# A change to a kernel

A Trainium2 kernel in Tile for eight cores. Each change is traced through the code before it is run; then its result is given, and at the end why.

## The inputs

From the reference program:

~~~python
D_MODEL = 1024
BATCH = 1
SEQ = 256
DEPTH = 1
DEC_BATCH = 1
DEC_SEQ = 2048
PAST_LEN = 128
GRID_W = 64
WIN_ROWS = 8
WIN_COLS = 16
NA_HEADS = 8
NA_HEAD_DIM = D_MODEL // 16
NA_WIDTH = NA_HEADS * NA_HEAD_DIM
F_GROUPS = 8
F_GROUP_DIM = D_MODEL // 16
F_WIDTH = F_GROUPS * F_GROUP_DIM
MIX_WIDTH = NA_WIDTH + F_WIDTH
IN_WIDTH = 4 * NA_WIDTH + 2 * F_WIDTH
Q_BLOCK_COLS = 16
N_COL_BLOCKS = GRID_W // Q_BLOCK_COLS
K_SLAB_COLS = 2 * Q_BLOCK_COLS
RMS_EPS = 1e-6
NEG_INF = -1e30
kernel_name = 'hybrid_na_fourier_encoder'
_drawn_inputs = setup_float32
def setup_float32(seed: int = 0) -> dict:
    key = jax.random.key(0)
    ks = jax.random.split(key, 12)
    f32 = jnp.float32
    nrm = lambda k, shp: jax.random.normal(k, shp, f32)
    return {
        'x_prompt': nrm(ks[0], (BATCH, SEQ, D_MODEL)),
        'x_sample': nrm(ks[1], (DEC_BATCH, DEC_SEQ, D_MODEL)),
        'w_in': nrm(ks[2], (DEPTH, D_MODEL, IN_WIDTH)) * D_MODEL ** -0.5,
        'rpb': nrm(ks[3], (DEPTH, NA_HEADS, 2 * WIN_ROWS - 1, 2 * WIN_COLS - 1)) * 0.5,
        'w_fourier': nrm(ks[4], (DEPTH, F_WIDTH, F_WIDTH)) * F_WIDTH ** -0.5,
        'b_fourier': nrm(ks[5], (DEPTH, F_WIDTH)) * 0.01,
        'g_pre': 1.0 + 0.1 * nrm(ks[6], (DEPTH, D_MODEL)),
        'g_na': 1.0 + 0.1 * nrm(ks[7], (DEPTH, NA_WIDTH)),
        'g_f': 1.0 + 0.1 * nrm(ks[8], (DEPTH, F_WIDTH)),
        'w_out': nrm(ks[9], (DEPTH, MIX_WIDTH, D_MODEL)) * MIX_WIDTH ** -0.5,
        'g_post': 1.0 + 0.1 * nrm(ks[10], (DEPTH, D_MODEL)),
    }
def setup_float32(seed=0):
    import zlib
    import numpy as np
    out = dict(_drawn_inputs(seed))
    spreads = {}
    factors = {'b_fourier': 7.811}
    for name, (base, spread) in spreads.items():
        noise = np.random.default_rng([zlib.crc32(name.encode()), seed]).standard_normal(out[name].shape)
        drawn = base * np.exp(spread * noise) if base else spread * noise
        out[name] = __import__('jax').numpy.asarray(drawn.astype(out[name].dtype))
    for name, factor in factors.items():
        out[name] = (out[name] * factor).astype(out[name].dtype)
    return out
def setup_inputs():
    return {k: jnp.asarray(v).astype(jnp.bfloat16) for k, v in setup_float32(0).items()}
~~~

## The kernel

This version passes the check below. Parts that the changes do not touch are left out, as marked.

~~~python
import contextlib
import numpy as np
import ml_dtypes
from concourse import mybir
import concourse.bass as bass
from concourse.libnrt import get_dma_mask_from_physical, logical_to_physical_core_id
BF = mybir.dt.bfloat16
F32 = mybir.dt.float32
ALU = mybir.AluOpType
ACTF = mybir.ActivationFunctionType
EPS = 1e-6
BIG = 1e30
NWARM = 14
SW, SWP = 64, 128
NPA, NPP = 23 * SW, 7 * SWP
def input_shard_spec():
    c = ("core_a", "core_b", "hbm")
    return {
        "x_prompt": (None, c, None),
        "x_sample": (None, c, None),
        "rpb": (None, c, None, None),
    }
def phys_of(arm, r):
    lg = arm.logical - arm.logical % 8 + r
    return logical_to_physical_core_id(lg, 0, trn_type="TRN2")
def bf(a):
    return np.ascontiguousarray(a).astype(ml_dtypes.bfloat16)
def make_consts():
    c = np.arange(64)
    ang = 2 * np.pi * np.outer(c, c) / 64
    C, S = np.cos(ang), np.sin(ang)
# ... lines 32 to 50 left out
    n1p = np.arange(128)[:, None]
    n1s = (s_ // 16 * 16 + s_ % 4 * 4 + s_ // 4 % 4)[:, None]
    G = np.zeros((128, 18, 2, 128))
    for n2 in range(18):
# ... lines 55 to 98 left out
    r = np.arange(128)
    mm = np.concatenate([r[:, None] % w == r[None, :] % w for w in (32, 64)], 1).astype(np.float32)
    return bf(np.eye(128)), bf(small), bf(G.reshape(128, 18 * 2 * 128)), mm, bf(ka.reshape(64, -1)), bf(qa.reshape(64, -1))
def kernel(tc, ins, outs):
# ... lines 103 to 111 left out
    NS = small_np.shape[1]
# ... lines 113 to 115 left out
    padd = nc.dram_tensor("padd", [16 * (NPA + 1)], BF)
    paddP = nc.dram_tensor("paddP", [64 * (NPP + 1)], BF)
    ET = mybir.EngineType
    BQ, BK, BV, BZA, BU, BZF = 0, 512, 1024, 1536, 2048, 2560
    V, S, P, T = nc.vector, nc.scalar, nc.gpsimd, nc.tensor
    with contextlib.ExitStack() as st:
        pool = st.enter_context(tc.sbuf_pool(name="sb", bufs=1))
        wpool = st.enter_context(tc.sbuf_pool(name="wp", bufs=1))
        rot = st.enter_context(tc.sbuf_pool(name="rot", bufs=2))
        rot3 = st.enter_context(tc.sbuf_pool(name="rot3", bufs=3))
        pj_pool = st.enter_context(tc.psum_pool(name="pj", bufs=3))
        qk_pool = st.enter_context(tc.psum_pool(name="qk", bufs=2))
        py_pool = st.enter_context(tc.psum_pool(name="py", bufs=3))
        pj = lambda: pj_pool.tile([128, 512], F32, name="pj")
        py = lambda: py_pool.tile([128, 512], F32, name="py")
        nbank = [0]
        def bank():
            nbank[0] += 1
            return (pj, qk)[nbank[0] // 2 % 2]()
        qk = lambda: qk_pool.tile([128, 512], F32, name="qk")
        st.enter_context(tc.manual_schedule(engines={ET.PE, ET.Activation, ET.DVE, ET.Pool, ET.SP}))
        def sbt(shape, dt, name):
            return pool.tile(shape, dt, name=name)
# ... lines 139 to 144 left out
        vt = sbt([16, 128], BF, "vt")
        gna = sbt([128, 4], BF, "gna")
        wuk, wqv = (wpool.tile([128, 16, 512], BF, name=n) for n in ("wuk", "wqv"))
        W = {BU: wuk[:, 0:8], BK: wuk[:, 8:16], BQ: wqv[:, 0:8], BV: wqv[:, 8:16]}
        W.update({b_: wpool.tile([128, 8, 512], BF, name=f"w{b_}")[:] for b_ in (BZA, BZF)})
        Gs = wpool.tile([128, 18, 2, 128], BF, name="Gs")
# ... lines 151 to 155 left out
        xrP = sbt([128, 256], BF, "xrP")
        mm_ = sbt([128, 256], F32, "mm_")
        chC, chP, W2, W2l = small[:, 0:64], small[:, 64:320], small[:, 320:384], small[:, 384:448]
        ones = small[:, 448:449]
        hT = sbt([128, 8, 288], BF, "hT")
        src = {t: sbt([128, 4, 288], BF, "s_" + t) for t in "kqv"}
        su, sup = sbt([128, 4, 256], BF, "su"), sbt([128, 4, 32], BF, "sup")
# ... lines 163 to 165 left out
        us = wpool.tile([128, 8, 256], BF, name="us")
        up = sbt([128, 8, 32], BF, "up")
        zs = sbt([128, 8, 288], BF, "zs")
        vecs = sbt([128, 16], F32, "vecs")
        halfg = sbt([128, 8], F32, "halfg")
        nhalf = sbt([128, 1], F32, "nhalf")
        yT = sbt([64, 4, 8, 64], BF, "yT")
# ... lines 173 to 186 left out
        xsc = wpool.tile([128, 3, 1024], BF, name="xsc")
# ... lines 188 to 191 left out
        nc.sync.dma_start(out=idt[:], in_=id_d[:])
        hold = [None]
        def load(out, in_):
            d = nc.sync.dma_start(out=out, in_=in_)
            if hold[0] is not None:
                tc.add_manual_dep(d.ins, hold[0].ins.name, mybir.DependencyInfo(mybir.DependencyClass.Sync, mybir.DependencyReason.DATA), reason="let the exchange go first")
                hold[0] = None
            return d
        def load_w(base, k0=0, k1=8):
            load(W[base][:, k0:k1], w_in.rearrange("(k p) n -> p k n", p=128)[:, k0:k1, base:base + 512])
        load_w(BU, 0, 4)
        nc.sync.dma_start(out=vt[0:8], in_=ins["g_pre"][0].rearrange("(k p) -> k p", p=128))
        nc.sync.dma_start(out=vt[8:12], in_=ins["b_fourier"][0].rearrange("(k p) -> k p", p=128))
        nc.sync.dma_start(out=vt[12:16], in_=ins["g_f"][0].rearrange("(k p) -> k p", p=128))
        load_w(BU, 4, 8)
        load_w(BK)
        nc.sync.dma_start(out=rp[:], in_=ins["rpb"][0].rearrange("a b c -> a (b c)").to_broadcast([64, 465]))
        load_w(BQ)
        nc.sync.dma_start(out=gna[:], in_=ins["g_na"][0].rearrange("(q j) -> q j", j=4))
        V.memset(warm[:], 0.0)
        actw = sbt([128, 1], F32, "actw")
        S.activation(out=actw[:], in_=warm[:, 0:1], func=ACTF.Exp)
        V.memset(nhalf[:], -0.5)
        P.memset(pad[:], 0.0)
        wps = py()
        for i in range(NWARM):
            T.matmul(wps[:], lhsT=warm[:, 0:128], rhs=warm[:], start=True, stop=True)
        def rsqrt(out, ss, n, Pn=128):
            t = rot3.tile([128, 1], F32, name="rs_t")
            V.tensor_scalar(out=t[:Pn], in0=ss, scalar1=1.0 / n, scalar2=EPS, op0=ALU.mult, op1=ALU.add)
            P.tensor_tensor(out=out, in0=t[:Pn], in1=nhalf[:Pn], op=ALU.pow)
        xt = [(xn[:, 0], 128), (xn[:, 1], 128), (xpn[:], 32)]
        ssh = sbt([128, 4], F32, "ssh")
        def rms(i):
            xa, Pn = xt[i]
            S.activation(out=xsc[:Pn, i, 0:512], in_=xa[:, 0:512], func=ACTF.Square, scale=1.0 / 32, accum_out=ssx[:Pn, i:i + 1])
            V.tensor_tensor_reduce(out=xsc[:Pn, i, 512:1024], in0=xa[:, 512:1024], in1=xa[:, 512:1024], scale=1.0 / 1024, scalar=EPS, op0=ALU.mult, op1=ALU.add, accum_out=ssh[:Pn, i:i + 1])
            P.tensor_tensor(out=ssx[:Pn, i:i + 1], in0=ssx[:Pn, i:i + 1], in1=ssh[:Pn, i:i + 1], op=ALU.add)
            P.tensor_tensor(out=inv[:Pn, i:i + 1], in0=ssx[:Pn, i:i + 1], in1=nhalf[:Pn], op=ALU.pow)
        for i in (2, 0, 1):
            rms(i)
        pv = qk()[:].bitcast(BF)
        phs = [pj()[:].bitcast(BF) for _ in range(3)]
        def xscale(i):
            xa, Pn = xt[i]
            V.tensor_scalar(out=xsc[:Pn, i], in0=xa, scalar1=inv[:Pn, i:i + 1], scalar2=None, op0=ALU.mult)
            for k in range(8):
                ph = phs[k // 3]
                o = (k % 3) * 288 + 128 * i
                T.transpose(ph[:, o:o + Pn], xsc[:Pn, i, k * 128:(k + 1) * 128], ident[:Pn, :Pn])
# ... lines 242 to 244 left out
        xscale(1)
        V.tensor_copy(out=vecs[:], in_=pv[:, 0:16])
        for k in range(8):
            pin = phs[k // 3][:, (k % 3) * 288:(k % 3 + 1) * 288]
            if k % 5 in (1, 3):
                S.activation(out=hT[:, k], in_=pin, func=ACTF.Copy, scale=vecs[:, k:k + 1])
            else:
                V.tensor_scalar(out=hT[:, k], in0=pin, scalar1=vecs[:, k:k + 1], scalar2=None, op0=ALU.mult)
        rpv = rp[:].rearrange("p (a b) -> p a b", b=31)
        V.tensor_scalar(out=pad[:, 0:NPA].rearrange("p (a b) -> p a b", b=SW)[:, 4:19, 16:47], in0=rpv, scalar1=-1.0, scalar2=None, op0=ALU.mult)
        V.tensor_scalar(out=pad[:, NPA:].rearrange("p (a b) -> p a b", b=SWP)[:, :, 48:79], in0=rpv[:, 4:11], scalar1=-1.0, scalar2=None, op0=ALU.mult)
        def loads_bias():
            load(padd[:].rearrange("(q n) -> q n", q=16)[:, 0:NPA], pad[0:16, 0:NPA])
            load(paddP[:].rearrange("(q n) -> q n", q=64)[:, 0:NPP], pad[:, NPA:])
            load(small[:], small_d[:])
            load_w(BV)
        def loads_raw():
            rawf = raw[:].rearrange("p a b -> p (a b)")[:, 0:15 * SW + 48]
            for R2 in range(2):
                load(rawf[64 * R2:64 * R2 + 64], bass.AP(padd, (7 - 4 * R2) * SW + 15, [[NPA, 16], [-SW, 4], [1, 15 * SW + 48]]))
            rawPf = rawP[:].rearrange("p a b -> p (a b)")[:, 0:5 * SWP + 64]
            for rr in range(2):
                load(rawPf[64 * rr:64 * rr + 64], bass.AP(paddP, (1 - rr) * SWP + 63, [[NPP, 64], [1, 5 * SWP + 64]]))
        def loads_G():
            load(Gs[:].rearrange("p a b c -> p (a b c)"), G_d[:])
        def loads_aug():
            load(kd[64:128].rearrange("p a b -> p (a b)"), ka_d[:])
            load(q2[64:128].rearrange("p a b -> p (a b)"), qa_d[:])
        def loads_zw():
            load_w(BZF)
            load_w(BZA)
            wfv = ins["w_fourier"][0].rearrange("(R c) n -> R c n", R=8)
            load(wf[:, 0], wfv[:, 2:33:2])
            load(wf[:, 1], wfv[:, 62:30:-2])
            load(wf[:, 2], wfv[:, 1:32:2])
            load(wf[:, 3], wfv[:, 63:32:-2])
            load(wf[15:128:16, 1], wfv[:, 0])
        def loads_out():
            load(wo[:, 4:8], wov[512:1024].rearrange("(k p) n -> p k n", p=128))
            load(wo[:, 0:4], wov[0:512].rearrange("(q j) n -> q j n", j=4))
            load(mm_[:], mm_d[:])
            for n in range(2):
                load(gpost[64 * n:64 * n + 64], ins["g_post"][:, 512 * n:512 * n + 512].to_broadcast([64, 512]))
                for r in range(4):
                    load(xr[64 * n + 16 * r:64 * n + 16 * r + 16], xs.rearrange("(r j c) d -> r c j d", r=4, j=4)[r, :, :, 512 * n:512 * n + 512])
            for g in range(4):
                load(gpostP[32 * g:32 * g + 32], ins["g_post"][:, 256 * g:256 * g + 256].to_broadcast([32, 256]))
                load(xrP[32 * g:32 * g + 32], xp[:, 256 * g:256 * g + 256])
        ev_n = [0]
        def evac(out, in_, scale=None):
            ev_n[0] += 1
            if ev_n[0] % 2:
                if scale is None:
                    V.tensor_copy(out=out, in_=in_)
                else:
                    V.tensor_scalar(out=out, in0=in_, scalar1=scale, scalar2=None, op0=ALU.mult)
            else:
                S.activation(out=out, in_=in_, func=ACTF.Copy, scale=1.0 if scale is None else scale)
        def reuse(name, shape=(128, 8, 512)):
            t = wpool.tile(list(shape), BF, name=name)
            return t[:].rearrange("p a b -> p (a b)")
        shared = [kd[:], qd[:], vd[:], us[:], up[:], fx[:], fxP[:]]
        with tc.collective(replica_groups=G8, shared_outs=shared, sems=7) as cc:
            def send(n, out, in_, pat, **kw):
                inc = cc.remote_dma_broadcast_einops(out, in_, remote_sem=cc.sems[n], rearrange=pat, **kw)
                hold[0] = cc.last_trigger
                cc.wait_inc(cc.sems[n], inc, acquire=[out])
            PAT = "R (S p) j f -> S (j p) R f"
            def proj(t, base, k_outer=False):
                if k_outer:
                    ps = [qk(), qk(), py(), py()]
                    for k in range(8):
                        for j in range(4):
                            T.matmul(ps[j][:, 0:288], lhsT=W[base][:, k, j:512:4], rhs=hT[:, k], start=(k == 0), stop=(k == 7))
                    for j in range(4):
                        evac(su[:, j].rearrange("p (a r b) -> p a b r", a=4, r=4), ps[j][:, 0:256].rearrange("p (a b r) -> p a b r", a=4, r=4))
                    for j in range(4):
                        evac(sup[:, j], ps[j][:, 256:288])
                else:
                    for j in range(4):
                        p = bank()
                        for k in range(8):
                            T.matmul(p[:, 0:288], lhsT=W[base][:, k, j:512:4], rhs=hT[:, k], start=(k == 0), stop=(k == 7))
                        evac(src[t][:, j], p[:, 0:288], -0.125 if t == "q" else None)
            loads_bias()
            loads_raw()
            loads_G()
            loads_aug()
            proj("u", BU, True)
            send(0, us[0:64], su[:], PAT, sizes={"S": 8})
            send(1, up[0:64], sup[:], PAT, sizes={"S": 8})
            P.memset(vd[64:128], 0.0)
            proj("k", BK)
            send(2, kd[0:64], src["k"][:], PAT, sizes={"S": 8})
            proj("q", BQ)
            send(3, qd[0:64], src["q"][:], PAT, sizes={"S": 8})
            P.tensor_copy(out=raw2[:].rearrange("p a t r -> p a r t"), in_=raw[:].rearrange("p (a r) t -> p a r t", r=4)[:, :, :, 0:48])
            proj("v", BV)
            hold[0] = None
            send(4, vd[0:64], src["v"][:], PAT, sizes={"S": 8})
            loads_zw()
            loads_out()
            P.tensor_copy(out=q2[0:64, 16:18].rearrange("p a (s f) -> p (a s) f", f=32), in_=qd[0:64, :, 256:288])
            for j in range(4):
                P.tensor_copy(out=q2[0:64, 4 * j:4 * j + 4].rearrange("p i (s f) -> p (i s) f", f=64), in_=qd[0:64, :, 64 * j:64 * j + 64])
            abyy = reuse("wuk", (128, 16, 512))
            AB = abyy[:, 0:1024].rearrange("p (a b) -> p a b", b=64)
            ABP = sbt([128, 2, 256], BF, "ABP")
            yy = abyy[:, 4096:8192]
            Yt = yy[:, 0:2048].rearrange("p (i n r c) -> p i n r c", i=16, n=16, r=2)
            YT = yy[:, 2048:4096].rearrange("p (a b) -> p a b", b=128)
            usf = us[:].rearrange("p a b -> p (a b)")
            upf = up[:].rearrange("p a b -> p (a b)")
            for g in range(2):
                p = bank()
                for e in range(8):
                    n2 = 8 * g + e
                    T.matmul(p[:, 64 * e:64 * e + 64], lhsT=usf[0:64, n2:2048:16], rhs=chC[0:64], start=True, stop=True)
                evac(AB[:, 8 * g:8 * g + 8], p[:].rearrange("p (a b) -> p a b", a=8))
            p = bank()
            for e in range(2):
                T.matmul(p[:, 256 * e:256 * e + 256], lhsT=upf[0:64, e:256:2], rhs=chP[0:64], start=True, stop=True)
            evac(ABP[:], p[:].rearrange("p (a b) -> p a b", a=2))
            for g in range(4):
                p = bank()
                for e in range(4):
                    n2 = 4 * g + e
                    o = p[:, 128 * e:128 * e + 128]
                    T.matmul(o[:, 0:64], lhsT=Gs[:, n2, 0], rhs=AB[:, n2], start=True, stop=True)
                    T.matmul(o[:, 64:128], lhsT=Gs[:, n2, 1], rhs=AB[:, n2], start=True, stop=True)
                pin = p[:].rearrange("p (n i c) -> p n i c", n=8, i=16)
                o = Yt[:, :, 4 * g:4 * g + 4].rearrange("p i n r c -> p (n r) i c")
                evac(o, pin)
            p = bank()
            o = p[0:64, 0:256]
            A0, B0, mB0 = ABP[:, 0, 0:64], ABP[:, 0, 64:128], ABP[:, 0, 128:192]
            A1, B1, mB1, mA1 = (ABP[:, 1, 64 * i:64 * i + 64] for i in range(4))
            for e, (la, lb) in enumerate(((A1, mB1), (mA1, B1))):
                for i, (l, g_) in enumerate(((A0, Gs[:, 16, 0]), (mB0, Gs[:, 16, 1]), (la, Gs[:, 17, 0]), (lb, Gs[:, 17, 1]))):
                    T.matmul(o[:, 128 * e:128 * e + 128], lhsT=l, rhs=g_, start=(i == 0), stop=(i == 3))
            evac(yfP_src[:], o)
            for g in range(2):
                p = bank()[:].bitcast(BF)
                for i in range(8):
                    T.transpose(p[:, 128 * i:128 * i + 128], Yt[:, 8 * g + i].rearrange("p a b c -> p (a b c)"), ident)
                evac(YT[:, 8 * g:8 * g + 8], p[:].rearrange("p (a b) -> p a b", b=128))
            for g in range(4):
                p = bank()
                ne = 4 if g < 3 else 3
                T.matmul(p[0:64, 0:128 * ne], lhsT=W2, rhs=YT[:, 4 * g:4 * g + ne], start=True, stop=True)
                if g == 3:
                    T.matmul(p[0:64, 384:512], lhsT=W2l, rhs=YT[:, 15], start=True, stop=True)
                evac(yf_src[:, 4 * g:4 * g + 4], p[0:64].rearrange("p (a b) -> p a b", b=128))
            send(5, fx[:].rearrange("p a b -> p (a b)").rearrange("p (a b) -> p a b", b=128), yf_src[:], "R (S j) i f -> S (R i) j f", sizes={"S": 8})
            send(6, fxP[:], yfP_src[:].rearrange("p (S f) -> p S f", S=8), "R (j p) S f -> S (R p) j f", sizes={"j": 4})
        CS = (0, 8, 24, 32)
        def vprompt():
            p = pj()[:].bitcast(BF)
            for a in range(2):
                T.matmul(p[:, 64 * a:64 * a + 64], lhsT=vp[:, 128 * a:128 * a + 128], rhs=ident[:, 0:64], is_transpose=True)
            V.tensor_copy(out=vS[:, 32:34, 0:64], in_=p[:, 0:128].rearrange("p (a b) -> p a b", b=64))
        vsp = {}
        def vs_pe(j):
            p = vsp[j] = pj()[:].bitcast(BF)
            for R in range(8):
                T.matmul(p[:, 64 * R:64 * R + 64], lhsT=vd[:, R, 4 * CS[j]:4 * CS[j] + 128], rhs=ident[:, 0:64], is_transpose=True)
        def vs_ev(j):
            S.activation(out=vS[:, 8 * j:8 * j + 8, 0:64], in_=vsp[j][:, 0:512].rearrange("p (a b) -> p a b", b=64), func=ACTF.Copy)
        rcs = [reuse(n, (128, 16, 512)).rearrange("p (r n) -> p r n", r=8) for n in ("wuk", "wqv")]
        rcP = reuse("us", (128, 8, 256)).rearrange("p (r n) -> p r n", r=8)
        def slot(c, r):
            if c == 4:
                return rcP[:, r]
            return rcs[c // 2][64 * (c % 2):64 * (c % 2) + 64, r]
# ... lines 419 to 427 left out
        with tc.collective(replica_groups=G8, shared_outs=[ya[:], yaP[:], rcP] + rcs, sems=11) as cc:
            def send(n, out, in_, pat, **kw):
                inc = cc.remote_dma_broadcast_einops(out, in_, remote_sem=cc.sems[n], rearrange=pat, **kw)
                cc.wait_inc(cc.sems[n], inc, acquire=[out])
            def gather(c):
                per = 16 if c == 4 else 32
                for arm in tc.SwitchCoreId([ET.Pool], n=128):
                    r = arm.logical % 8
                    me, t = phys_of(arm, r), phys_of(arm, 0)
                    m = get_dma_mask_from_physical(me, t)
                    kw = dict(remote_sem=cc.sems[5 + c], local_sem=cc.sems[10], pid=t % 8, routing_id=arm.pa.rid, dma_engine_mask=m)
                    if c == 4:
                        cc.remote_dma(slot(c, r), mine[c][:], **kw)
                    elif r != 0:
                        for n in range(2):
                            cc.remote_dma(slot(c, r)[:, 512 * n:512 * n + 512], mine[c][64 * n:64 * n + 64], **kw)
                    if c == 3:
                        cc.wait_inc(cc.sems[10], (9 if r else 1) * bin(m).count("1"), acquire_for_writing=[t_[:] for t_ in mine], block_collective=True)
                    if r == 0:
                        cc.wait_inc(cc.sems[5 + c], (4 if c == 4 else 3) * per + 4 * per // 2, acquire=[slot(c, q) for q in range(0 if c == 4 else 1, 8)])
                for arm in tc.SwitchCoreId([ET.SP], n=128):
                    if arm.logical % 8 == 0:
                        if c < 4:
                            for n in range(2):
                                nc.sync.dma_start(out=o1own[c, :, :, 512 * n:512 * n + 512], in_=mine[c][64 * n:64 * n + 64])
                        for r in range(4):
                            if c == 4:
                                nc.sync.dma_start(out=o0[r], in_=rcP[32 * r:32 * r + 32])
                            else:
                                h = 64 * (c % 2) + 16 * r
                                nc.sync.dma_start(out=o1[c, r, :, 1:8], in_=rcs[c // 2][h:h + 16, 1:8])
            tiles = [("p", 0), ("p", 1)] + [("s", j, i) for j in range(4) for i in range(4)]
            NB = 3
            Pt = [sbt([128, 512], BF, f"P{i}") for i in range(NB)]
            state = {}
            def s_qk(i):
                t = tiles[i]
                ps = qk()
                if t[0] == "s":
# ... lines 467 to 470 left out
                    bias = raw2[:, ch0:ch0 + b - a, t0:t0 + 32].rearrange("p a t r -> p a (t r)")
                    T.matmul(ps[:, 0:n], lhsT=q2[:, 4 * j + ii], rhs=kd[:, a:b, 4 * CS[j]:4 * CS[j] + 128], start=True, stop=True)
                    vsl = [8 * j + R for R in range(a, b)]
                    w = 128
                else:
                    n, w = 256, 64
                    bias = rawP[:, 2 - 2 * t[1]:6 - 2 * t[1], 0:64]
                    T.matmul(ps[:, 0:n], lhsT=q2[:, 16 + t[1]], rhs=kd[:, :, 256:288], start=True, stop=True)
                    vsl = [32, 33]
                state[i] = dict(n=n, vsl=vsl, ps=ps, bias=bias, w=w)
            def s_min(i):
                d = state[i]
                n, w, ps, bias = d["n"], d["w"], d["ps"], d["bias"]
                Lt = rot.tile([128, 512], F32, name="Lt")
                mn = rot3.tile([128, 1], F32, name="mn")
                g3 = lambda x: x[:, 0:n].rearrange("p (a b) -> p a b", b=w)
                V.tensor_tensor_reduce(out=g3(Lt), in0=g3(ps), in1=bias, scale=1.0, scalar=3e38, op0=ALU.add, op1=ALU.min, accum_out=mn[:])
                d.update(Lt=Lt, mn=mn)
            def s_exp(i):
                d = state[i]
                n = d["n"]
                rs = rot.tile([128, 1], F32, name="rs")
                S.activation(out=Pt[i % NB][:, 0:n], in_=d["Lt"][:, 0:n], func=ACTF.Exp, bias=d["mn"][:], scale=-1.0, accum_out=rs[:])
                d["rs"] = rs
            def s_norm(i, between):
                d = state[i]
                rr = rot.tile([128, 1], F32, name="rr")
                V.reciprocal(out=rr[:], in_=d["rs"][:])
                between()
                dg = d["dg"] = rot3.tile([128, 128], BF, name="dg")
                V.tensor_scalar(out=dg[:], in0=ident, scalar1=rr[:], scalar2=None, op0=ALU.mult)
            def s_pt(i):
                d = state[i]
                d["py"] = py()
                p = d["py"]
                for m in range(len(d["vsl"])):
                    T.matmul(p[:, 128 * m:128 * m + 128], lhsT=Pt[i % NB][:, 128 * m:128 * m + 128], rhs=d["dg"][:], start=True, stop=True)
                PT = d["PT"] = rot3.tile([128, 512], BF, name="PT")
                S.activation(out=PT[:, 0:d["n"]], in_=p[:, 0:d["n"]], func=ACTF.Copy)
            def s_pv(i):
                for x in (0, 1):
                    state[i - 1 + x]["y"] = state[i]["py"][64 * x:64 * x + 64, 0:128]
                for m in range(4):
                    for x in (0, 1):
                        d = state[i - 1 + x]
                        if m < len(d["vsl"]):
                            T.matmul(d["y"], lhsT=vS[:, d["vsl"][m]], rhs=d["PT"][:, 128 * m:128 * m + 128], start=(m == 0), stop=(m == len(d["vsl"]) - 1), tile_position=(0, 64 * x))
            def s_y(i):
                t, y = tiles[i], state[i]["y"]
                if t[0] == "s":
                    o = yT[:, t[1], 2 * t[2]:2 * t[2] + 2].rearrange("p a b -> p (a b)")
                else:
                    o = yTP[:, 4 * t[1]:4 * t[1] + 4].rearrange("p a b -> p (a b)")
                V.tensor_copy(out=o, in_=y)
                PA = "R (j p) S f -> S (R p) j f"
                if i == 1:
                    send(4, yaP[:], yTP[:], PA, sizes={"j": 4})
                elif t[0] == "s" and t[2] == 3:
                    send(t[1], ya[:, t[1]], yT[:, t[1]], PA, sizes={"j": 4})
            fd = {}
            def z_pe(m):
                p = fd["z", m] = pj()
                for k in range(8):
                    lw = W[BZA][:, k, m:512:4] if m < 4 else W[BZF][:, k, 128 * (m - 4):128 * (m - 4) + 128]
                    T.matmul(p[:, 0:288], lhsT=lw, rhs=hT[:, k], start=(k == 0), stop=(k == 7))
            def z_ev(m):
                p = fd["z", m]
                th = rot.tile([128, 288], BF, name="th")
                sg = rot.tile([128, 288], BF, name="sg")
                S.activation(out=th[:], in_=p[:, 0:288], func=ACTF.Tanh, scale=0.5)
                V.scalar_tensor_tensor(out=sg[:], in0=th[:], scalar=1.0, in1=p[:, 0:288], op0=ALU.add, op1=ALU.mult)
                g = halfg[:, 4 + m:5 + m] if m < 4 else halfg[:, m - 4:m - 3]
                if m < 4:
                    P.tensor_scalar(out=zs[:, m], in0=sg[:], scalar1=g, scalar2=None, op0=ALU.mult)
                else:
                    P.tensor_scalar(out=zs[:, m, 0:256].rearrange("p (a r c) -> p a r c", a=4, r=4), in0=sg[:, 0:256].rearrange("p (a c r) -> p a r c", a=4, r=4), scalar1=g, scalar2=None, op0=ALU.mult)
                    P.tensor_scalar(out=zs[:, m, 256:288], in0=sg[:, 256:288], scalar1=g, scalar2=None, op0=ALU.mult)
            def yf_pe(m):
                p = fd["f", m] = pj()
                for j in range(4):
                    T.matmul(p[:, 0:256], lhsT=wf[:, j, 128 * m:128 * m + 128], rhs=fx[:, j].rearrange("p (r a c) -> p a r c", r=4, a=4), start=(j == 0), stop=(j == 3))
                for j in range(4):
                    T.matmul(p[:, 256:288], lhsT=wf[:, j, 128 * m:128 * m + 128], rhs=fxP[:, j], start=(j == 0), stop=(j == 3))
            def yf_ev(m):
                p = fd["f", m]
                bfv = vecs[:, 8 + m:9 + m]
                V.scalar_tensor_tensor(out=mf[:, m], in0=p[:, 0:288], scalar=bfv, in1=zs[:, 4 + m], op0=ALU.add, op1=ALU.mult)
            def yf_late(m):
                S.activation(out=sqf[:, m], in_=fd["f", m][:, 0:288], func=ACTF.Square, bias=vecs[:, 8 + m:9 + m])
            def grp(c):
                return (4, 32, 256) if c == 4 else (2, 64, 512)
            def tok(t, j, c):
                return t[:, j, 256:288] if c == 4 else t[:, j, 64 * c:64 * c + 64]
            def mm_tok(p, lh, rhs, c, js=range(4)):
                G, nt, _ = grp(c)
                for j in js:
                    for g in range(G):
                        T.matmul(p[nt * g:nt * g + nt], lhsT=lh(j), rhs=rhs(j, g), start=(j == 0), stop=(j == 3), tile_position=(0, nt * g))
            def rs_n(out, in_, n):
                w = in_.shape[-1]
                t = rot3.tile([128, w], F32, name=f"rs{w}")
                V.tensor_scalar(out=t[:], in0=in_, scalar1=1.0 / n, scalar2=EPS, op0=ALU.mult, op1=ALU.add)
                P.tensor_tensor(out=out, in0=t[:], in1=nhalf[:].to_broadcast([128, w]), op=ALU.pow)
            def os_pe():
                p = fd["os"] = pj()
                for c in range(5):
                    mm_tok(p[:, c:c + 1], lambda j: tok(sqf, j, c), lambda j, g: ones, c)
            def os_ev():
                rs_n(inf[:], fd["os"][:, 0:5], 512)
            def of_pe(c, js=range(4)):
                w = grp(c)[2]
                if 0 in js:
                    fd["of", c] = pj()
                p = fd["of", c]
                mm_tok(p[:, 0:w], lambda j: tok(mf, j, c), lambda j, g: wo[:, 4 + j, w * g:w * g + w], c, js)
            def of_ev(c):
                w = grp(c)[2]
                S.activation(out=of[c], in_=fd["of", c][:, 0:w], func=ACTF.Copy, scale=inf[:, c:c + 1])
            fs = {}
            def fb(c):
                nt = grp(c)[1]
                sqa = rot3.tile([128, 4, 64], BF, name="sqa")
                ma = rot3.tile([128, 4, 64], BF, name="ma")
                fs[c] = dict(sq=sqa[:, :, 0:nt], ma=ma[:, :, 0:nt], ya=yaP[:] if c == 4 else ya[:, c])
                fq(c)
            def rc(t, c):
                return t if c == 4 else t.rearrange("p j (r c) -> p j c r", r=4)
            def cr(t, c):
                return t if c == 4 else t.rearrange("p j (c r) -> p j c r", r=4)
            def fa(c):
                d = fs[c]
                zv = zs[:, 0:4, 256:288] if c == 4 else zs[:, 0:4, 64 * c:64 * c + 64]
                V.tensor_tensor(out=rc(d["ma"], c), in0=cr(d["ya"], c), in1=cr(zv, c), op=ALU.mult)
            def fq(c):
                if c in (2, 3):
                    S.activation(out=rc(fs[c]["sq"], c), in_=cr(fs[c]["ya"], c), func=ACTF.Square)
                else:
                    P.tensor_tensor(out=rc(fs[c]["sq"], c), in0=cr(fs[c]["ya"], c), in1=cr(fs[c]["ya"], c), op=ALU.mult)
            def fs_pe(c):
                p = fs[c]["ps"] = (qk if c in (2, 3) else pj)()
                mm_tok(p[:, 0:1], lambda j: fs[c]["sq"][:, j], lambda j, g: ones, c)
                fs[c]["ina"] = rot.tile([128, 1], F32, name="ina")
            def fs_ev(c):
                rs_n(fs[c]["ina"][:], fs[c]["ps"][:, 0:1], 512)
            def fm_pe(c):
                w = grp(c)[2]
                p = fs[c]["pm"] = pj()
                mm_tok(p[:, 0:w], lambda j: fs[c]["ma"][:, j], lambda j, g: wo[:, j, w * g:w * g + w], c)
            def fm_o(c):
                d = fs[c]
                w = grp(c)[2]
                o = d["o"] = rot.tile([128, 512], F32, name="o")[:, 0:w]
                d["junk"] = rot.tile([128, 512], BF, name="junk")[:, 0:w]
                d["ss"] = rot.tile([128, 1], F32, name="ss")
                V.scalar_tensor_tensor(out=o, in0=d["pm"][:, 0:w], scalar=d["ina"][:], in1=of[c], op0=ALU.mult, op1=ALU.add)
            def fm_op(c, eng):
                d = fs[c]
                d["op"] = rot.tile([128, 512], F32, name="op")[:, 0:grp(c)[2]]
                eng.tensor_tensor(out=d["op"], in0=d["o"], in1=gpostP[:] if c == 4 else gpost[:], op=ALU.mult)
            def fm_ev(c):
                fm_o(c)
                fm_op(c, P)
            def fm_late(c):
                d = fs[c]
                h = 288 if c == 3 else grp(c)[2]
                S.activation(out=d["junk"][:, 0:h], in_=d["o"][:, 0:h], func=ACTF.Square, accum_out=d["ss"][:])
                if c == 3:
                    d["ss2"] = rot.tile([128, 1], F32, name="ss2")
                    V.tensor_tensor_reduce(out=d["junk"][:, h:512], in0=d["o"][:, h:512], in1=d["o"][:, h:512], scale=1.0, scalar=0.0, op0=ALU.mult, op1=ALU.add, accum_out=d["ss2"][:])
            def fr_bank(c):
                fs[c]["pr"] = (qk if c in (2, 3, 4) else pj)()
            def fr_pe(c):
                if "pr" not in fs[c]:
                    fr_bank(c)
                p = fs[c]["pr"]
                parts = ["ss", "ss2"] if c == 3 else ["ss"]
                for n in parts:
                    T.matmul(p[:, 0:1], lhsT=mm_[:, 0:128] if c == 4 else mm_[:, 128:256], rhs=fs[c][n][:], start=(n == "ss"), stop=(n == parts[-1]))
            def fr_ev(c):
                fs[c]["ino"] = rot.tile([128, 1], F32, name="ino")
                rs_n(fs[c]["ino"][:], fs[c]["pr"][:, 0:1], 1024)
            def fo(c):
                d = fs[c]
                V.scalar_tensor_tensor(out=mine[c][:], in0=d["op"], scalar=d["ino"][:], in1=xrP[:] if c == 4 else xr[:, c], op0=ALU.mult, op1=ALU.add)
                gather(c)
            V.tensor_scalar(out=halfg[:, 0:4], in0=vecs[:, 12:16], scalar1=0.5, scalar2=None, op0=ALU.mult)
            V.tensor_scalar(out=halfg[:, 4:8], in0=gna[:], scalar1=0.5, scalar2=None, op0=ALU.mult)
            nop = lambda *a: None
            FL = {"ra": (fr_bank, nop, nop), "z": (z_pe, z_ev, nop), "yf": (yf_pe, yf_ev, yf_late), "os": (os_pe, os_ev, nop), "of": (of_pe, nop, of_ev), "fq": (nop, fb, nop), "fa": (nop, fa, nop), "fs": (fs_pe, fs_ev, nop), "fm": (fm_pe, fm_ev, fm_late), "fr": (fr_pe, fr_ev, nop), "fo": (nop, fo, nop), "vs": (vs_pe, nop, vs_ev)}
            plan = """z4|z5|z6|z7|yf0|yf1 vs1|yf2|yf3 vs2|fq4 z0|z1 os|fq0 z2 vs3 fs4|z3 fs0|fa0 fa4 of0|fm0 fq1|fa1 ra0 of1 fr0|fs1 fo0 fm1|of4 fr1"""
            sched = {}
            for i, fl in enumerate(plan.split("|")):
                sched[i] = [(f.rstrip("01234567"), *(int(c) for c in f[-1:] if c.isdigit())) for f in fl.split()]
            NT = len(tiles)
            s_qk(0)
            for i in range(len(sched)):
                if i == 2:
                    V.tensor_copy(out=vp[:].rearrange("p (s f) -> p s f", f=32), in_=vd[:, :, 256:288])
                def ys():
                    if 0 <= i - 4 < NT and i % 2:
                        s_y(i - 5)
                        s_y(i - 4)
# ... lines 673 to 685 left out
                for f in post:
                    if f[0] == "of":
                        of_ev(*f[1:])
                if 0 <= i - 2 < NT:
                    s_pt(i - 2)
# ... lines 691 to 699 left out
                for f in sched.get(i, []):
                    FL[f[0]][0](*f[1:])
            def warm_pe(n):
                p = py()
                for _ in range(n):
                    T.matmul(p[:], lhsT=warm[:, 0:128], rhs=warm[:], start=True, stop=True)
            s_norm(15, lambda: (s_y(12), s_y(13)))
            s_min(17)
            fr_ev(1)
            s_exp(16)
            s_exp(17)
            s_pt(15)
            of_ev(4)
            fm_pe(4)
            s_norm(16, nop)
            s_pt(16)
            of_pe(2, (0,))
            s_norm(17, nop)
            fb(2)
            s_pt(17)
            of_pe(2, (1,))
            fo(1)
            fm_o(4)
            fa(2)
            s_pv(15)
            of_pe(2, (2,))
            fs_pe(2)
            of_pe(2, (3,))
            fm_late(4)
            fm_op(4, P)
            s_y(14)
            s_y(15)
            fs_ev(2)
            s_pv(17)
            s_y(16)
            s_y(17)
            fm_pe(2)
            of_pe(3, (0,))
            fr_pe(4)
            of_pe(3, (1, 2, 3))
            of_ev(2)
            fm_o(2)
            fr_ev(4)
            fm_op(2, V)
            fm_late(2)
            warm_pe(1)
            fr_pe(2)
            warm_pe(1)
            fr_ev(2)
            fo(4)
            fb(3)
            fa(3)
            of_ev(3)
            fs_pe(3)
            fm_pe(3)
            fs_ev(3)
            fo(2)
            fm_o(3)
            fm_late(3)
            fm_op(3, P)
            fr_pe(3)
            fr_ev(3)
            fo(3)
~~~

## The check

Each version is built for the chip and then run in the instruction-level simulator with its race detector on. The run must end, and the outputs must be finite and agree with the reference within bounds. A version can fail by a data race, a semaphore race, a deadlock, NaN or inf, wrong values, a read of memory that it has not written, or a refusal by the build. The simulator fills memory that was never written with NaN and refuses most reads of bytes that still belong to an earlier tile. Tile gives a tile its slot at its first write; tiles of one tag take their slots in the order in which the code first writes them, while other ready work may be reordered; a deadlock over slots is found when the kernel is built.

## Change 1, to the kernel above

~~~diff
--- before.py
+++ after.py
@@ -271,7 +271,6 @@
             load(kd[64:128].rearrange("p a b -> p (a b)"), ka_d[:])
             load(q2[64:128].rearrange("p a b -> p (a b)"), qa_d[:])
         def loads_zw():
-            load_w(BZF)
             load_w(BZA)
             wfv = ins["w_fourier"][0].rearrange("(R c) n -> R c n", R=8)
             load(wf[:, 0], wfv[:, 2:33:2])
@@ -330,6 +329,7 @@
             loads_raw()
             loads_G()
             loads_aug()
+            load_w(BZF, 0, 4)
             proj("u", BU, True)
             send(0, us[0:64], su[:], PAT, sizes={"S": 8})
             send(1, up[0:64], sup[:], PAT, sizes={"S": 8})
@@ -338,6 +338,7 @@
             send(2, kd[0:64], src["k"][:], PAT, sizes={"S": 8})
             proj("q", BQ)
             send(3, qd[0:64], src["q"][:], PAT, sizes={"S": 8})
+            load_w(BZF, 4, 8)
             P.tensor_copy(out=raw2[:].rearrange("p a t r -> p a r t"), in_=raw[:].rearrange("p (a r) t -> p a r t", r=4)[:, :, :, 0:48])
             proj("v", BV)
             hold[0] = None
@@ -347,6 +348,26 @@
             P.tensor_copy(out=q2[0:64, 16:18].rearrange("p a (s f) -> p (a s) f", f=32), in_=qd[0:64, :, 256:288])
             for j in range(4):
                 P.tensor_copy(out=q2[0:64, 4 * j:4 * j + 4].rearrange("p i (s f) -> p (i s) f", f=64), in_=qd[0:64, :, 64 * j:64 * j + 64])
+            fd = {}
+            def z_pe(m):
+                p = fd["z", m] = pj()
+                for k in range(8):
+                    lw = W[BZA][:, k, m:512:4] if m < 4 else W[BZF][:, k, 128 * (m - 4):128 * (m - 4) + 128]
+                    T.matmul(p[:, 0:288], lhsT=lw, rhs=hT[:, k], start=(k == 0), stop=(k == 7))
+            def z_ev(m):
+                p = fd["z", m]
+                th = rot.tile([128, 288], BF, name="th")
+                sg = rot.tile([128, 288], BF, name="sg")
+                S.activation(out=th[:], in_=p[:, 0:288], func=ACTF.Tanh, scale=0.5)
+                V.scalar_tensor_tensor(out=sg[:], in0=th[:], scalar=1.0, in1=p[:, 0:288], op0=ALU.add, op1=ALU.mult)
+                g = halfg[:, 4 + m:5 + m] if m < 4 else halfg[:, m - 4:m - 3]
+                if m < 4:
+                    P.tensor_scalar(out=zs[:, m], in0=sg[:], scalar1=g, scalar2=None, op0=ALU.mult)
+                else:
+                    P.tensor_scalar(out=zs[:, m, 0:256].rearrange("p (a r c) -> p a r c", a=4, r=4), in0=sg[:, 0:256].rearrange("p (a c r) -> p a r c", a=4, r=4), scalar1=g, scalar2=None, op0=ALU.mult)
+                    P.tensor_scalar(out=zs[:, m, 256:288], in0=sg[:, 256:288], scalar1=g, scalar2=None, op0=ALU.mult)
+            V.tensor_scalar(out=halfg[:, 0:4], in0=vecs[:, 12:16], scalar1=0.5, scalar2=None, op0=ALU.mult)
+            V.tensor_scalar(out=halfg[:, 4:8], in0=gna[:], scalar1=0.5, scalar2=None, op0=ALU.mult)
             abyy = reuse("wuk", (128, 16, 512))
             AB = abyy[:, 0:1024].rearrange("p (a b) -> p a b", b=64)
             ABP = sbt([128, 2, 256], BF, "ABP")
@@ -383,11 +404,14 @@
                 for i, (l, g_) in enumerate(((A0, Gs[:, 16, 0]), (mB0, Gs[:, 16, 1]), (la, Gs[:, 17, 0]), (lb, Gs[:, 17, 1]))):
                     T.matmul(o[:, 128 * e:128 * e + 128], lhsT=l, rhs=g_, start=(i == 0), stop=(i == 3))
             evac(yfP_src[:], o)
+            z_pe(4)
             for g in range(2):
                 p = bank()[:].bitcast(BF)
                 for i in range(8):
                     T.transpose(p[:, 128 * i:128 * i + 128], Yt[:, 8 * g + i].rearrange("p a b c -> p (a b c)"), ident)
                 evac(YT[:, 8 * g:8 * g + 8], p[:].rearrange("p (a b) -> p a b", b=128))
+            z_ev(4)
+            z_pe(5)
             for g in range(4):
                 p = bank()
                 ne = 4 if g < 3 else 3
@@ -395,6 +419,7 @@
                 if g == 3:
                     T.matmul(p[0:64, 384:512], lhsT=W2l, rhs=YT[:, 15], start=True, stop=True)
                 evac(yf_src[:, 4 * g:4 * g + 4], p[0:64].rearrange("p (a b) -> p a b", b=128))
+            z_ev(5)
             send(5, fx[:].rearrange("p a b -> p (a b)").rearrange("p (a b) -> p a b", b=128), yf_src[:], "R (S j) i f -> S (R i) j f", sizes={"S": 8})
             send(6, fxP[:], yfP_src[:].rearrange("p (S f) -> p S f", S=8), "R (j p) S f -> S (R p) j f", sizes={"j": 4})
         CS = (0, 8, 24, 32)
@@ -527,24 +552,6 @@
                     send(4, yaP[:], yTP[:], PA, sizes={"j": 4})
                 elif t[0] == "s" and t[2] == 3:
                     send(t[1], ya[:, t[1]], yT[:, t[1]], PA, sizes={"j": 4})
-            fd = {}
-            def z_pe(m):
-                p = fd["z", m] = pj()
-                for k in range(8):
-                    lw = W[BZA][:, k, m:512:4] if m < 4 else W[BZF][:, k, 128 * (m - 4):128 * (m - 4) + 128]
-                    T.matmul(p[:, 0:288], lhsT=lw, rhs=hT[:, k], start=(k == 0), stop=(k == 7))
-            def z_ev(m):
-                p = fd["z", m]
-                th = rot.tile([128, 288], BF, name="th")
-                sg = rot.tile([128, 288], BF, name="sg")
-                S.activation(out=th[:], in_=p[:, 0:288], func=ACTF.Tanh, scale=0.5)
-                V.scalar_tensor_tensor(out=sg[:], in0=th[:], scalar=1.0, in1=p[:, 0:288], op0=ALU.add, op1=ALU.mult)
-                g = halfg[:, 4 + m:5 + m] if m < 4 else halfg[:, m - 4:m - 3]
-                if m < 4:
-                    P.tensor_scalar(out=zs[:, m], in0=sg[:], scalar1=g, scalar2=None, op0=ALU.mult)
-                else:
-                    P.tensor_scalar(out=zs[:, m, 0:256].rearrange("p (a r c) -> p a r c", a=4, r=4), in0=sg[:, 0:256].rearrange("p (a c r) -> p a r c", a=4, r=4), scalar1=g, scalar2=None, op0=ALU.mult)
-                    P.tensor_scalar(out=zs[:, m, 256:288], in0=sg[:, 256:288], scalar1=g, scalar2=None, op0=ALU.mult)
             def yf_pe(m):
                 p = fd["f", m] = pj()
                 for j in range(4):
@@ -632,20 +639,17 @@
                 fm_op(c, P)
             def fm_late(c):
                 d = fs[c]
-                h = 288 if c == 3 else grp(c)[2]
-                S.activation(out=d["junk"][:, 0:h], in_=d["o"][:, 0:h], func=ACTF.Square, accum_out=d["ss"][:])
                 if c == 3:
-                    d["ss2"] = rot.tile([128, 1], F32, name="ss2")
-                    V.tensor_tensor_reduce(out=d["junk"][:, h:512], in0=d["o"][:, h:512], in1=d["o"][:, h:512], scale=1.0, scalar=0.0, op0=ALU.mult, op1=ALU.add, accum_out=d["ss2"][:])
+                    V.tensor_tensor_reduce(out=d["junk"], in0=d["o"], in1=d["o"], scale=1.0, scalar=0.0, op0=ALU.mult, op1=ALU.add, accum_out=d["ss"][:])
+                else:
+                    S.activation(out=d["junk"], in_=d["o"], func=ACTF.Square, accum_out=d["ss"][:])
             def fr_bank(c):
                 fs[c]["pr"] = (qk if c in (2, 3, 4) else pj)()
             def fr_pe(c):
                 if "pr" not in fs[c]:
                     fr_bank(c)
                 p = fs[c]["pr"]
-                parts = ["ss", "ss2"] if c == 3 else ["ss"]
-                for n in parts:
-                    T.matmul(p[:, 0:1], lhsT=mm_[:, 0:128] if c == 4 else mm_[:, 128:256], rhs=fs[c][n][:], start=(n == "ss"), stop=(n == parts[-1]))
+                T.matmul(p[:, 0:1], lhsT=mm_[:, 0:128] if c == 4 else mm_[:, 128:256], rhs=fs[c]["ss"][:], start=True, stop=True)
             def fr_ev(c):
                 fs[c]["ino"] = rot.tile([128, 1], F32, name="ino")
                 rs_n(fs[c]["ino"][:], fs[c]["pr"][:, 0:1], 1024)
@@ -653,11 +657,9 @@
                 d = fs[c]
                 V.scalar_tensor_tensor(out=mine[c][:], in0=d["op"], scalar=d["ino"][:], in1=xrP[:] if c == 4 else xr[:, c], op0=ALU.mult, op1=ALU.add)
                 gather(c)
-            V.tensor_scalar(out=halfg[:, 0:4], in0=vecs[:, 12:16], scalar1=0.5, scalar2=None, op0=ALU.mult)
-            V.tensor_scalar(out=halfg[:, 4:8], in0=gna[:], scalar1=0.5, scalar2=None, op0=ALU.mult)
             nop = lambda *a: None
             FL = {"ra": (fr_bank, nop, nop), "z": (z_pe, z_ev, nop), "yf": (yf_pe, yf_ev, yf_late), "os": (os_pe, os_ev, nop), "of": (of_pe, nop, of_ev), "fq": (nop, fb, nop), "fa": (nop, fa, nop), "fs": (fs_pe, fs_ev, nop), "fm": (fm_pe, fm_ev, fm_late), "fr": (fr_pe, fr_ev, nop), "fo": (nop, fo, nop), "vs": (vs_pe, nop, vs_ev)}
-            plan = """z4|z5|z6|z7|yf0|yf1 vs1|yf2|yf3 vs2|fq4 z0|z1 os|fq0 z2 vs3 fs4|z3 fs0|fa0 fa4 of0|fm0 fq1|fa1 ra0 of1 fr0|fs1 fo0 fm1|of4 fr1"""
+            plan = """z6|z7|z0|z1|yf0|yf1 vs1|yf2|yf3 vs2|fq4 z2|z3 os|fq0 vs3 fs4 of0|fa4 of4 fs0|fa0 fm0 fm4|fq1 ra0 fr0 fr4|fo4 fa1 of1|fs1 fo0 fm1|fr1"""
             sched = {}
             for i, fl in enumerate(plan.split("|")):
                 sched[i] = [(f.rstrip("01234567"), *(int(c) for c in f[-1:] if c.isdigit())) for f in fl.split()]
@@ -709,24 +711,20 @@
             s_exp(16)
             s_exp(17)
             s_pt(15)
-            of_ev(4)
-            fm_pe(4)
+            of_pe(2, (0, 1))
             s_norm(16, nop)
             s_pt(16)
-            of_pe(2, (0,))
+            of_pe(2, (2,))
             s_norm(17, nop)
             fb(2)
             s_pt(17)
-            of_pe(2, (1,))
+            of_pe(2, (3,))
             fo(1)
-            fm_o(4)
             fa(2)
             s_pv(15)
-            of_pe(2, (2,))
+            of_pe(3, (0,))
             fs_pe(2)
-            of_pe(2, (3,))
-            fm_late(4)
-            fm_op(4, P)
+            of_ev(2)
             s_y(14)
             s_y(15)
             fs_ev(2)
@@ -734,24 +732,20 @@
             s_y(16)
             s_y(17)
             fm_pe(2)
-            of_pe(3, (0,))
-            fr_pe(4)
             of_pe(3, (1, 2, 3))
-            of_ev(2)
             fm_o(2)
-            fr_ev(4)
             fm_op(2, V)
             fm_late(2)
             warm_pe(1)
             fr_pe(2)
-            warm_pe(1)
-            fr_ev(2)
-            fo(4)
+            warm_pe(2)
             fb(3)
             fa(3)
+            fr_ev(2)
             of_ev(3)
             fs_pe(3)
             fm_pe(3)
+            warm_pe(4)
             fs_ev(3)
             fo(2)
             fm_o(3)
~~~

### Trace

1. Hunks in order.
   - `loads_zw` loses `load_w(BZF)`. Its halves move before `proj("u")` and after `send(3)` (SP queue, `hold`).
   - `fd`, `z_pe`, `z_ev` and the two `halfg` writes move into the first collective (tags pj, th, sg).
   - `z_pe(4)`, `z_ev(4)`, `z_pe(5)`, `z_ev(5)` go among the Fourier stages.
   - `fm_late(3)` becomes one DVE reduction, and `ss2` goes from `fm_late` and `fr_pe`.
   - `plan` is rewritten.
   - The tail loses group 4's work, re-splits `of_pe(2)`/`of_pe(3)`, moves `of_ev(2)` and `fr_ev(2)`, and runs `warm_pe` with other counts.

2. BZF loads. Do both halves land before `z_pe(4)`? They write `W[BZF][:, 0:4]` and `[:, 4:8]`, which together are the k = 0..7 that the matmuls read, under the same tile name. The second half takes the `hold[0]` dependency on the trigger of `send(3)`. That trigger needs `src["q"]`, hence `W[BQ]`, loaded near the top of the SP order. `W[BV]` and `raw` are also issued earlier, in `loads_bias()` and `loads_raw()`. Nothing before the trigger needs a later SP load, so there is no cycle.

3. `halfg` reads `vecs` (copied from `pv` before hT) and `gna` (an early DMA). Both writers precede it, and `z_ev(4)` comes later on. `fd` and the functions are locals of `kernel`, still visible in the second collective.

4. PSUM in the first collective. Banks 1 to 12 serve k, q, v; 13 and 14 AB; 15 ABP; 16 to 19 the G stage; 20 yfP; 21 and 22 the transposes; 23 to 26 the W2 stage. By `nbank // 2 % 2`, 20 and 21 are pj, 22 and 23 qk, 24 and 25 pj, 26 qk. z4 overlaps at most 20 and 21: three pj tiles for three slots. z5 overlaps 24 and 25, after `z_ev(4)` has been issued to free z4. Every evacuation depends only on earlier PE work, so the slots close.

5. `fm_late(3)`: `d["o"]` and `d["junk"]` are already 512-wide slices, and both inputs are SBUF. `fr_pe` then does one matmul with `start=True, stop=True` on `ss`. The sum covers the same 512 columns, so the values hold.

6. How the plan is executed. The printed end of the loop body runs `for f in sched.get(i, []): FL[f[0]][0](*f[1:])`, so slot 0 of step i runs last in iteration i. Slot 1 holds `z_ev`, `fs_ev` and `fr_ev`, which read tiles that slot 0 creates, so slot 1 of step i belongs to iteration i+1. The printed `for f in post` for "of" and the tail's explicit `fr_ev(1)` after step 16's `fr1` agree. The lines dispatching slot 1 are left out; this lag is inferred from the printed ones.

7. New steps: 0 z6, 1 z7, 2 z0, 3 z1, 4 yf0, 5 yf1 vs1, 6 yf2, 7 yf3 vs2, 8 fq4 z2, 9 z3 os, 10 fq0 vs3 fs4 of0, 11 fa4 of4 fs0, 12 fa0 fm0 fm4, 13 fq1 ra0 fr0 fr4, 14 fo4 fa1 of1, 15 fs1 fo0 fm1, 16 fr1. That is 17 steps, as before.

8. Group 4: `fb(4)` in iteration 9, `fs_pe(4)` end of 10, `fs_ev(4)` 11, `fa(4)` and `of_ev(4)` 12, `fm_pe(4)` end of 12, `fm_o(4)` 13, `fr_pe(4)` end of 13, `fr_ev(4)` 14, `fo(4)` 15. Each producer precedes its consumer.

9. Group 0: `fb(0)` 11, `fs_pe(0)` end of 11, `fs_ev(0)` 12. Step 12 lists both fa0 and fm0. Is `ma` of group 0 written when `fm_pe(0)` reads it? `"fm": (fm_pe, fm_ev, fm_late)` puts `fm_pe(0)` at the end of iteration 12. `"fa": (nop, fa, nop)` puts `fa(0)` in slot 1, so iteration 13. The matmul reads `lhsT=fs[c]["ma"][:, j]`; the only writer of that tile is `V.tensor_tensor(out=rc(d["ma"], c), ...)` inside `fa`. `fb(0)` merely calls `rot3.tile` for it and writes `sqa` through `fq`.

10. Could another line write it sooner? In the old plan fa0 stood in step 12 and fm0 in step 13, so `fa(0)` (iteration 13) preceded `fm_pe(0)` (end of 13). In the new plan group 4 has fa4 in 11 and fm4 in 12, and group 1 has fa1 in 14 and fm1 in 15. Only group 0 lost its step of distance. `ma` for group 0 is a fresh rot3 tile with no prior writer in program order, so Tile has no write to wait for. The PE read therefore comes ahead of the first write: memory never written, or no slot yet.

11. Group 1: `fb(1)` 14, `fa(1)` 15, `fs_pe(1)` and `fm_pe(1)` end of 15, `fm_o(1)` 16 after `fs_ev(1)`. That order is sound. For op, `fo(4)` in 15 and `fo(0)` before `fm_ev(1)` in 16 free slots in time.

12. qk in step 13: `fr_pe(4)` takes a qk slot next to the score tiles. Its reader `fr_ev(4)` and the score readers `s_min` are DVE work that needs only earlier work. The order of `s_qk` inside the loop is left out, but no cycle shows.

13. pj in step 10: vs3, fs4 and of0 fill three slots once `z_ev(3)` and `os_ev` of iteration 10 have released theirs. Tail: of2, of3 and fm2 fill three, with fr1 freed by `fr_ev(1)`; fm3 follows `of_ev(2)` and `fm_o(2)`.

14. Gathers: the order becomes 4, 0, 1, 2, 3. The `sems[10]` wait stays in `c == 3`, which is still last, with 4×2+1 = 9 transfers for r ≠ 0 and 1 for r = 0. The count agrees.

15. Weighing. The loads, banks, sums and gathers close. The one fault is in the plan string: fa0 and fm0 share step 12, so the group 0 product reads `ma` one iteration before it is produced. It does not depend on timing, since the program order itself is inverted. The forecast is a read of unwritten memory, met at `fm_pe(0)`; NaN or a build refusal would be secondary forms. The remaining doubt is the left-out slot-1 dispatch, which might treat fa specially.

Verdict before the run: it reads memory that it has not written, or goes out of bounds (chance of passing: 24 in 100).

### Result

The version read memory that it had not written, or went out of bounds.

~~~text
concourse.bass_interp.WorkerFailure: Worker process crashed during simulation: 1 (exit code 1), 2 (exit code 1), 3 (exit code 1), 4 (exit code 1), 5 (exit code 1), 6 (exit code 1), 7 (exit code 1), 8 (exit code 1)
Worker 1 raised RuntimeError: Attempt to read data for sbuf tensor ma_1116 (id: 163) accessed memory that's uninitialized
(The other workers' errors are in this exception's `raised`, and on stderr.)
~~~

## Trying a fix

Step 9 of the trace already finds this fault. The tensor `ma_1116` in worker 1's message is the `ma` tile that `fm_pe(0)` reads, and all 8 workers stop the same way. The repair must put `fa(0)` before `fm_pe(0)`; moving `fa0` into step 11 does so without delaying any consumer.

~~~diff
--- before.py
+++ after.py
@@ -660,5 +660,5 @@
             nop = lambda *a: None
             FL = {"ra": (fr_bank, nop, nop), "z": (z_pe, z_ev, nop), "yf": (yf_pe, yf_ev, yf_late), "os": (os_pe, os_ev, nop), "of": (of_pe, nop, of_ev), "fq": (nop, fb, nop), "fa": (nop, fa, nop), "fs": (fs_pe, fs_ev, nop), "fm": (fm_pe, fm_ev, fm_late), "fr": (fr_pe, fr_ev, nop), "fo": (nop, fo, nop), "vs": (vs_pe, nop, vs_ev)}
-            plan = """z6|z7|z0|z1|yf0|yf1 vs1|yf2|yf3 vs2|fq4 z2|z3 os|fq0 vs3 fs4 of0|fa4 of4 fs0|fa0 fm0 fm4|fq1 ra0 fr0 fr4|fo4 fa1 of1|fs1 fo0 fm1|fr1"""
+            plan = """z6|z7|z0|z1|yf0|yf1 vs1|yf2|yf3 vs2|fq4 z2|z3 os|fq0 vs3 fs4 of0|fa4 of4 fs0 fa0|fm0 fm4|fq1 ra0 fr0 fr4|fo4 fa1 of1|fs1 fo0 fm1|fr1"""
             sched = {}
             for i, fl in enumerate(plan.split("|")):
~~~

`fa(0)` then likely runs in iteration 12, after `fb(0)` of iteration 11 has made its tile and before `fm_pe(0)` at the end of 12. Its inputs `ya[:, 0]` and `zs[:, 0:4]` are produced by then. The first writes of `ma` keep the order 4, 0, 1, and three slots suffice. No bank and no semaphore count changes. The risk left is a second fault, hidden so far, in the tail or in the new order of the gathers. Chance of passing: 83 in 100.

The patched version passed the check.

The run confirms that moving `fa0` one step earlier cures the fault, and that gather order 4, 0, 1, 2, 3 passes; the patched version was not run on a chip. Every part of the change stays. Putting `fm0` in step 13 alone would restore only the order of this pair: `fr0` stands in step 13 too, and `fr_pe(0)` would then ask for `fs[c]["ss"]` before `fm_o(0)` makes it. "all 8 workers stop the same way" goes too far: the message gives exit code 1 for all, the error only for worker 1. The iteration numbers rest on the left-out dispatch.

## Why change 1 failed

The rule comes from `FL` and the lag between its slots: an `fa` must stand in the plan at least one step before the `fm` of its group. Tile orders accesses by program order, so a read issued ahead of the only writer waits for no write. Before the change, `fa0` in step 12 and `fm0` in step 13 kept that distance.

A chip would be harmed (not run): TensorE would multiply whatever SBUF held, giving wrong group 0 outputs.

The trace in hindsight. The forecast was right and by the real cause. Steps 9 and 10 decided it, and both hold.

The count in step 14 holds when recounted. The code announces `(9 if r else 1) * bin(m).count("1")`: four groups at two sends plus group 4 make 9 for r ≠ 0, and r = 0 sends group 4 alone.

Step 6 rested on left-out dispatch lines; the results support its lag. The patched version keeps the moved loads, banks and `fm_late` unchanged, which settles those doubts for the simulator. It also keeps step 14's gather order, group 4 first.

To carry over. When a plan string of a software pipeline is reshuffled, check for each item which slot writes its operand and which slot reads it: a slot-1 writer listed in the same step as its slot-0 reader runs after it.
